# A change to a kernel

A Trainium2 kernel in raw Bass. Each change is traced through the code before it is run; then its result is given, and at the end why.

## The inputs

From the reference program:

~~~python
D_MODEL = 1024
BATCH = 1
SEQ = 512
DEPTH = 2
MIX_WIDTH = D_MODEL
MLA_HEADS = 8
MLA_NOPE_DIM = 64
MLA_ROPE_DIM = 32
MLA_V_DIM = 64
MLA_Q_LORA = 384
MLA_KV_LORA = 256
MLA_WIDTH = MLA_HEADS * MLA_V_DIM
ROPE_THETA = 10000.0
Q_BLOCK = 128
CONV_CH = MIX_WIDTH - MLA_WIDTH
CONV_GROUPS = 8
CONV_K = 31
IN_COLS = MLA_Q_LORA + MLA_KV_LORA + MLA_ROPE_DIM + 2 * CONV_CH
D_FF = 2816
FFN_CONV_K = 3
EPS = 1e-6
DEPTH_2 = 1
HEAD_DIM = 64
N_HEADS = D_MODEL // HEAD_DIM
NSA_HEADS = N_HEADS // 2
SWA_HEADS = N_HEADS - NSA_HEADS
NSA_KV = 2
NSA_GROUP = NSA_HEADS // NSA_KV
SWA_KV = 2
SWA_GROUP = SWA_HEADS // SWA_KV
MIX_WIDTH_2 = (NSA_HEADS + SWA_HEADS) * HEAD_DIM
SWA_WINDOW = 128
NSA_WINDOW = 512
CMP_LEN = 32
CMP_STRIDE = 16
CMP_HIDDEN = 256
SLC_BLOCK = 64
SLC_TOPK = 16
NSA_BRANCHES = 3
BAND_QBLOCK = 128
SLC_QCHUNK = 64
CONV_WIDTH = 3
RMS_EPS = 1e-6
NEG = -1e30
BIG = 1e9
IN_WIDTH = int(sum(IN_SIZES))
IN_SPLITS = [int(v) for v in np.cumsum(IN_SIZES)[:-1]]
def setup_inputs(seed=0):
    out = dict(first_inputs(seed))
    for name, value in second_inputs(seed + 1).items():
        if name != "x":
            out[name + "_2"] = value
    return out
def setup_inputs(seed=0):
    import zlib
    import numpy as np
    out = dict(_drawn_inputs(seed))
    spreads = {}
    factors = {'g_mix': 5.745,
     'g_q': 8.0,
     'g_kv': 8.0,
     'g_conv_ln': 4.236,
     'b_conv_ln': 3.011,
     'g_ffn': 3.615,
     'b_dw_ffn': 2.997,
     'swa_sinks_2': 5.153,
     'conv_b_2': 3.495,
     'b_dw_conv': 3.233}
    for name, (base, spread) in spreads.items():
        noise = np.random.default_rng([zlib.crc32(name.encode()), seed]).standard_normal(out[name].shape)
        drawn = base * np.exp(spread * noise) if base else spread * noise
        out[name] = __import__('jax').numpy.asarray(drawn.astype(out[name].dtype))
    for name, factor in factors.items():
        out[name] = (out[name] * factor).astype(out[name].dtype)
    return out
~~~

## The kernel

This version passes the check below. Parts that the changes do not touch are left out, as marked.

~~~python
import concourse.bass as bass
from concourse import mybir
from contextlib import ExitStack, contextmanager
import numpy as np
P = 128
D, SEQ, DEPTH = 1024, 512, 2
KD = D // P
NT = SEQ // P
EPS = 1e-6
H, NOPE, ROPE, VD = 8, 64, 32, 64
HQ = NOPE + ROPE
QL, KVL = 384, 256
KQ, KKV = QL // P, KVL // P
CCH = D - H * VD
KC = CCH // P
TAPS = 31
PAD = TAPS // 2
SCALE1 = HQ ** -0.5
FF = 2816
KF = FF // P
RAW = 4
SPL = 2
SLAB = 1024
S_IN = 0
S_UQ = S_IN + 2 * KC + KQ + KKV + 1
S_UKV = S_UQ + H // 2
S_O = S_UKV + 2
S_UP = S_O + KD
S_DN = S_UP + 2 * KF
DN_K = (6, 6, 5, 5)
SLABS = S_DN + 4 * KD
GROUPS = SLABS // RAW
assert SLABS % RAW == 0 and sum(DN_K) == KF
Q_VAR = KC + 1
Q_O = Q_VAR + KD
Q_DN = Q_O + KD + 1
IN_ORDER = [("a", 0), ("g", 0), ("a", 1), ("g", 1), ("c", 0), ("c", 1), ("c", 2), ("c", 3), ("c", 4),
            ("a", 2), ("g", 2), ("a", 3), ("g", 3), ("r", 0)]
I_CQ, I_CKV = 7, 9
O_ORDER = (6, 7, 0, 1, 2, 3, 4, 5)
C_GMIX, C_GFFN, C_GQ, C_GKV, C_BCONV, C_GLN, C_BLN, C_BFFN, C_W0 = 0, 8, 16, 19, 21, 25, 29, 33, 77
C_CONV = 128
TAPS_ALONE = 8
def tap_order():
    left = {c: 0 for c in range(KC)}
    order = [(0, k) for k in range(TAPS_ALONE)]
    left[0] = TAPS_ALONE
    for c in range(1, KC):
        while left[c - 1] < TAPS:
            order += [(c - 1, left[c - 1]), (c, left[c])]
            left[c - 1], left[c] = left[c - 1] + 1, left[c] + 1
    return order + [(KC - 1, k) for k in range(left[KC - 1], TAPS)]
TAP_ORDER = tap_order()
C_W1, C_W2 = 256, 300
C_GNX = 344
LCOLS = 384
C2 = LCOLS * DEPTH
H2, HD2, KV2 = 8, 64, 2
CL, CS, CHID = 32, 16, 256
NC = (SEQ - CL) // CS + 1
# ... lines 61 to 63 left out
ROPED = [("kc", 0, 512), ("ks", 0, 768), ("kw", 0, 1024), ("kx", 0, 1816)] + \
    [("qn", j, j * P) for j in range(4)] + [("qx", j, 1304 + j * P) for j in range(4)]
T_ORDER = [("vc", 0, 640)] + ROPED
NG = 3 * H2
VG_COLS = ((0, 896, 128), (128, 1152, 128 + NG), (256 + NG, 1944, 128))
VG, VG_K = 384 + NG, 2
S2_V = len(T_ORDER)
S2_CMP = S2_V + KD // VG_K
JS = CL // 2
# ... lines 73 to 76 left out
SC_CMP, SC_SLC, SC_WIN, SC_SWA = range(4)
PAIRS = H2 // 2
def nsa_units(c):
    return [(b, c, t) for t in range(NT) for b in (SC_SLC, SC_WIN)]
UNITS = nsa_units(0) + nsa_units(1) + [(SC_SWA, c, t) for c in range(PAIRS) for t in range(NT)] + nsa_units(2) + nsa_units(3)
CHUNKS = [(SC_WIN, 0), (SC_WIN, 1)] + [(SC_SWA, c) for c in range(PAIRS)] + [(SC_WIN, 2), (SC_WIN, 3)]
U_MID = 4 * NT + PAIRS * NT
def keys_of(b, t):
    return (max(0, t - 1), min(2, t + 1)) if b == SC_SWA else (0, t + 1)
HALVES = [0]
for _b, _c, _t in UNITS:
    HALVES.append(HALVES[-1] + (keys_of(_b, _t)[1] + 1) // 2)
K_EYE, K_SWAP, K_DIAG, K_PREV, K_CMP, K_ROWV, K_INVF, K_TURN, K_SIGN, K_COS, K_SIN = (
    0, 128, 256, 384, 512, 512 + NT * NC, 637, 638, 639, 640, 1152)
KCOLS = 1664
class Tally:
    def __init__(self, sem, before, per):
        self.sem, self.before, self.per = sem, before, per
    def at(self, layer, n):
        return layer * self.per + (n + self.before)
class Link:
    def __init__(self, eng, sem):
        self.eng, self.sem, self.base, self.n, self.total = eng, sem, 0, 0, 0
    def __call__(self, ins):
        self.n += 1
        self.total += 1
        ins.then_inc(self.sem, 1)
        self.eng.wait_ge(self.sem, self.base + self.n)
    @contextmanager
    def loop(self, trips, per):
        outer, before = self.base + self.n, self.total
        with self.eng.Fori(0, trips) as i:
            self.base, self.n = i * per + outer, 0
            yield i
            assert self.total - before == per, (self.total - before, per)
        self.base, self.n, self.total = outer + trips * per, 0, before + trips * per
def build(nc, A, out):
    f32, f32r, bf16, i32 = mybir.dt.float32, mybir.dt.float32r, mybir.dt.bfloat16, mybir.dt.int32
    ALU, ACT, AX = mybir.AluOpType, mybir.ActivationFunctionType, mybir.AxisListType
    ctx = ExitStack()
    with ctx:
        def sb(name, shape, dt=f32):
            return ctx.enter_context(nc.sbuf_tensor(name, shape, dt))
        def sem(name):
            return ctx.enter_context(nc.semaphore(name))
        x = sb("x", [P, KD, SEQ])
        H_HI = -(-nc.sbuf_base // 32) * 32
        h_hi = sb("h_hi", [P, KD, SEQ], f32r)
        h_lo = sb("h_lo", [P, KD, SEQ], f32r)
# ... lines 126 to 128 left out
        const = sb("const", [P, KCOLS])
# ... lines 130 to 137 left out
        tz = sb("tz", [P, 4, SEQ])
# ... lines 139 to 148 left out
        gates = sb("gates", [P, NT * NG])
# ... lines 150 to 154 left out
        ARENA = 88 * 1024
        A0 = -(-nc.sbuf_base // 128) * 128
        sb("arena", [P, ARENA // 4 + 32])
        def at(name, shape, off, dt=f32):
            n = int(np.prod(shape[1:])) * 4
            assert off + n <= ARENA, (name, off + n)
            return nc.alloc_sbuf_tensor_at(name, shape, dt, offset=A0 + off)
        KB = 1024
# ... lines 163 to 175 left out
        qT = at("qT", [P, H, SEQ], 30 * KB)
        kT = at("kT", [P, H, SEQ], 46 * KB)
        vN = at("vN", [P, NT, H * VD], 62 * KB)
        yq = at("yq", [P, KC, 2, SEQ], 30 * KB, f32r)
        uq = at("uq", [P, KC, 2, SEQ], 46 * KB, f32r)
        u_pad = at("u_pad", [P, KC, SEQ + 2 * PAD], 70 * KB)
        cacc = at("cacc", [P, KC, SEQ], 79 * KB)
        a_hi = at("a_hi", [P, KF, SEQ], 0, f32r)
        a_lo = at("a_lo", [P, KF, SEQ], 44 * KB, f32r)
        qn = at("qn", [P, 4, SEQ], 0)
        qx = at("qx", [P, 4, SEQ], 8 * KB)
        k2 = {n: at(f"k2_{n}", [P, KV2, SEQ], (16 + 4 * i) * KB) for i, n in enumerate(("ks", "kw", "kx"))}
        kc_rot = at("kc_rot", [P, SEQ], 28 * KB)
        vc_raw = at("vc_raw", [P, SEQ], 30 * KB)
        v2 = at("v2", [P, NT, 3 * P], 32 * KB)
        ct_all = at("ct_all", [P, PAIRS, NT, 2, P], 38 * KB)
        yw = at("yw", [P, PAIRS, SEQ], 38 * KB)
        yn = at("yn", [P, PAIRS, SEQ], 74 * KB)
        xe = at("xe", [P, 2, JS + 1, 64], 56 * KB)
        xe_hi = at("xe_hi", [P, 2, JS + 1, 64], 38 * KB, f32r)
        xe_lo = at("xe_lo", [P, 2, JS + 1, 64], 47 * KB, f32r)
        hidc = at("hidc", [P, 2, CHID], 65 * KB)
        pr2 = at("pr2", [P, 3, 2, SEQ], 54 * KB)
        pt2 = at("pt2", [P, 2, 2 * NT, P], 66 * KB)
        cs = at("cs", [P, 2, NT * PAIRS, NC], 28 * KB)
        mixp = at("mixp", [P, KD, SEQ], 0)
        mix = at("mix", [P, KD, SEQ], 68 * KB)
        hid = at("hid", [P, 4, 2 * NC], 84 * KB)
        kcT = at("kcT", [P, 2 * NC], 85 * KB)
        vcn = at("vcn", [P, KV2 * HD2], 85 * KB + 512)
        w2k = at("w2k", [P, 2, 2 * HD2], 86 * KB)
        w2v = at("w2v", [P, 2, HD2], 87 * KB)
        mixg = nc.alloc_sbuf_tensor_at("mixg", [P, KD, SEQ], f32, offset=H_HI)
        x_out = nc.alloc_sbuf_tensor_at("x_out", [P, NT, D], f32, offset=H_HI + KD * SEQ * 4)
        bank = [ctx.enter_context(nc.psum_tensor(f"bank{i}", [P, SEQ], f32)) for i in range(8)]
        STAT = bank[7]
        C_B, CT_B = (bank[4], bank[5]), (bank[6], bank[7])
        S2_B = ((bank[0], bank[1]), (bank[2], bank[3]))
        S_B, T_B, O_B = ((bank[4], bank[5]), (bank[2], bank[7])), (bank[6], bank[0]), (bank[1], bank[3])
        OUT_B = ((0, 1), (2, 3), (4, 6), (0, 1))
        OUT_T = ((1, 4), (2, 5), (3, 6), (7, 8))
        UQ_B, K_B, V_B = ((0, 1), (2, 3), (4, 5), (0, 6)), (4, 2), (0, 1, 3, 6)
        raw_ready = [sem(f"raw_ready{i}") for i in range(RAW)]
        def tally(name, before=0, per=0):
            return Tally(sem(name), before, per)
        hi_ready = tally("hi_ready", 0, SLABS)
        lo_ready = tally("lo_ready", RAW, SLABS)
        slab_used = tally("slab_used", 0, SLABS)
        loaded = [sem(f"loaded{i}") for i in range(3)]
        x_loaded = [sem(f"x_loaded{t}") for t in range(NT)]
        rows_ready = [sem(f"rows_ready{i}") for i in range(DEPTH + 1)]
        in_done = tally("in_done")
# ... lines 228 to 259 left out
        ST, SU = H * NT, H // 2 * NT
# ... lines 261 to 288 left out
        rc_done = tally("rc_done")
        sw_done = tally("sw_done")
        rope_done = tally("rope_done")
        v2_done, gate_done = tally("v2_done"), tally("gate_done")
# ... lines 293 to 304 left out
        def kview(ap):
            return ap.rearrange("l (k p) n -> p (l k) n", p=P)
        d_in, d_uq, d_ukv, d_o, d_up, d_dn = (kview(A[n]) for n in ("w_in", "w_uq", "w_ukv", "w_o", "w_up", "w_down"))
        d_in2, d_out2, d_up2, d_dn2 = (kview(A[n]) for n in ("w_in_2", "w_out_2", "w_up_2", "w_down_2"))
        def rows_of(ap):
            return ap.rearrange("(r c) -> r c", c=P)
        ROWS = [[] for _ in range(DEPTH + 1)]
        def put(c, src):
            assert c % P + src.shape[0] <= P
            ROWS[c // LCOLS].append((rows[c % P:c % P + src.shape[0], c // P, :], src))
# ... lines 315 to 330 left out
        JOINED = (S_IN + IN_ORDER.index(("c", 0)), S_O + 5)
        def slot(n0, k, n):
            return raw[:, n0 % RAW, 0:k * n].rearrange("p (k n) -> p k n", k=k)
        def parts(n0, k, n):
            return tuple(w[:, n0 % SPL, 0:k * n].rearrange("p (k n) -> p k n", k=k) for w in (w_hi, w_lo))
# ... lines 336 to 357 left out
        def _(sp):
            def load(g, n0, dst, src):
                if n0 not in JOINED or isinstance(g, int):
                    sp.wait_ge(lo_ready.sem, g * RAW + (n0 + (n0 + 1 in JOINED and not isinstance(g, int)) - RAW + 1 + lo_ready.before))
                sp.dma_start(dst, src).then_inc(raw_ready[n0 % RAW], 16)
            def load_up(g, s0, i, src, k0):
                for s in range(4):
                    load(g, s0 + s, slot(s0 + s, KD, P),
                         src[:, bass.ds(k0, KD), bass.ds(i * (2 * P) + (s // 2 * P + s % 2 * FF), P)])
            def load_down(g, s0, i, src, k0):
                for s in range(8):
                    load(g, s0 + s, slot(s0 + s, DN_K[s % 4], P),
                         src[:, bass.ds(k0 + sum(DN_K[:s % 4]), DN_K[s % 4]), bass.ds(i * (2 * P) + s // 4 * P, P)])
            sp.dma_start(pos_i[:, :], A["positions"].to_broadcast([P, SEQ])).then_inc(loaded[2], 16)
            sp.dma_start(const[:, 0:K_COS], A["consts"][:, 0:K_COS]).then_inc(loaded[0], 16)
            for t in range(NT):
                sp.dma_start(x_in[:, t, :], A["x"][0, t * P:(t + 1) * P, :]).then_inc(x_loaded[t], 16)
            sp.dma_start(const[:, K_COS:], A["consts"][:, K_COS:]).then_inc(loaded[1], 16)
            sp.wait_ge(fixed_p.sem, 1)
            for b in range(1, DEPTH + 1):
                for dst, src in ROWS[b]:
                    sp.dma_start(dst, src).then_inc(rows_ready[b], 16)
            sp.dma_start(sinks[:, :], A["swa_sinks_2"].to_broadcast([P, H2])).then_inc(sinks_ready, 16)
            with sp.Fori(0, DEPTH) as L:
# ... lines 382 to 413 left out
            for dst, t in ((w2k[:, :, 0:HD2], 0), (w2k[:, :, HD2:], 0), (w2v[:, :, :], 1)):
                sp.dma_start(dst, A["cmp_w2_2"][0, t].rearrange("(m p) n -> p m n", p=P)).then_inc(w2_ready, 16)
            for t in range(2):
                for q in range(JS // 4):
# ... lines 418 to 431 left out
        def _(pe):
            mm = nc.tensor.matmul
            def mm3(o, w, m, start, stop):
                (wh, wl), (mh, ml) = w, m
                mm(o, wh, mh, start=start, stop=False)
                mm(o, wh, ml, start=False, stop=False)
                return mm(o, wl, mh, start=False, stop=stop)
            def slab_ready(g, n0):
                pe.wait_ge(lo_ready.sem, g * RAW + (n0 + 1 + lo_ready.before))
            def sums_latent(L, c0, n, n_free):
                pe.wait_ge(ve_done.sem, ve_done.at(L, 1))
                pe.wait_ge(rstd_done.sem, rstd_done.at(L, n_free))
                mm(STAT[:, :], ones[0:n, :], zr[0:n, 1, :], start=True, stop=False)
                pe.wait_ge(csq_done.sem, csq_done.at(L, c0 + n))
                for c in range(c0, c0 + n):
                    last = mm(STAT[:, :], ones[:, :], csq[:, c % 4, :], start=False, stop=c == c0 + n - 1)
                last.then_inc(stat_done.sem, 1)
            def sums(L, n_ready, n_free):
                pe.wait_ge(ssq_done.sem, ssq_done.at(L, n_ready - 1))
                if n_free is not None:
                    pe.wait_ge(rstd_done.sem, rstd_done.at(L, n_free))
                mm(STAT[:, :], ones[:, :], ssq[:, :], start=True, stop=False)
                pe.wait_ge(ssq_done.sem, ssq_done.at(L, n_ready))
                mm(STAT[:, :], ones[:, :], sq[:, :], start=False, stop=True).then_inc(stat_done.sem, 1)
            def turn_rows(b):
                pe.wait_ge(rows_ready[b], 16 * len(ROWS[b]))
                for q in range(3):
                    last = nc.tensor.transpose(bank[4 + b][:, q * P:(q + 1) * P], rows[:, 3 * b + q, :], eye)
                last.then_inc(setup_t.sem, 1)
# ... lines 461 to 473 left out
            def up_slab(g, L, i, s, s0, order, k0, between=None):
                slab_ready(g, s0 + s)
                pe.wait_ge(z_done.sem, z_done.at(L, i * 4 + (s - 3)))
                w = parts(s0 + s, KD, P)
                for n, k in enumerate(order):
                    if k0 is not None:
                        pe.wait_ge(op_lo.sem, op_lo.at(L, k0 + n + 1))
                    last = mm3(bank[s][:, :], (w[0][:, k, :], w[1][:, k, :]), (h_hi[:, k, :], h_lo[:, k, :]),
                               n == 0, n == KD - 1)
                last.then_inc(slab_used.sem, 1)
            def up(g, L, i, s0, order):
                for s in range(4):
                    up_slab(g, L, i, s, s0, order, None)
            def down(g, L, i, s0, xn, behind=None):
                for s in range(8):
                    m = s // 4
                    slab_ready(g, s0 + s)
                    if s % 4 == 0:
                        pe.wait_ge(x_done.sem, x_done.at(L, i * 2 + (xn + m - 1)))
                    kk = sum(DN_K[:s % 4])
                    pe.wait_ge(al_done.sem, al_done.at(L, kk + DN_K[s % 4]))
                    w = parts(s0 + s, DN_K[s % 4], P)
                    for k in range(DN_K[s % 4]):
                        last = mm3(bank[4 + m][:, :], (w[0][:, k, :], w[1][:, k, :]),
                                   (a_hi[:, kk + k, :], a_lo[:, kk + k, :]), kk + k == 0, kk + k == KF - 1)
                    last.then_inc(slab_used.sem, 1)
                    if behind:
                        behind(s)
            with pe.Fori(0, DEPTH) as L:
# ... lines 503 to 552 left out
                def scores(u):
# ... lines 554 to 564 left out
                    for e in range(2):
                        mm(S_B[u % 2][e][:, :], qT[0:HQ, 2 * c + e, t * P:(t + 1) * P], kT[0:HQ, 2 * c + e, :],
                           start=True, stop=True).then_inc(s_done.sem, 1)
                scores(0)
                pe.wait_ge(qn_done.sem, qn_done.at(L, H))
# ... lines 570 to 594 left out
                def values(u):
                    c, t = divmod(u, NT)
                    if c >= 2 and t == 0:
                        pe.wait_ge(y_lo.sem, y_lo.at(L, c - 1))
                    pe.wait_ge(pt_done.sem, pt_done.at(L, 2 * (u + 1)))
                    for k in range(NT):
                        for e in range(2):
                            h = 2 * c + e
                            last = mm(O_B[c % 2][e * VD:(e + 1) * VD, t * P:(t + 1) * P], vN[:, k, h * VD:(h + 1) * VD],
                                      pt[:, u % 2, 2 * k + e, :], start=k == 0, stop=k == NT - 1)
                    last.then_inc(o_done.sem, 1)
# ... lines 606 to 612 left out
                def wo(m, z, k0, k1):
                    n0 = S_O + 4 * z + (m // 2 if z == 0 else O_ORDER.index(m) // 2)
                    w = parts(n0, KC, 2 * P)
                    for k in range(k0, k1):
                        kk = KC * z + k
                        last = mm3(bank[m][:, :], [p[:, k, m % 2 * P:(m % 2 + 1) * P] for p in w],
                                   [(uq if z else yq)[:, k, x, :] for x in range(2)], kk == 0, kk == KD - 1)
                    return last
# ... lines 621 to 651 left out
                        last = wo(m, 1, k, k + 1)
                    last.then_inc(o_even.sem if i % 2 == 0 else slab_used.sem, 1)
                up_slab(g, L, 0, 0, S_UP, O_ORDER, KQ + KKV)
                pe.wait_ge(ssq_done.sem, ssq_done.at(L, Q_O))
                pe.wait_ge(rstd_done.sem, rstd_done.at(L, 4))
                mm(STAT[:, :], ones[:, :], ssq[:, :], start=True, stop=False)
                pe.wait_ge(xs_done.sem, xs_done.at(L, KD))
                mm(STAT[:, :], ones[:, :], tz[:, (KD - 1) % 4, :], start=False, stop=True).then_inc(stat_done.sem, 1)
                for s in range(1, 4):
                    up_slab(g, L, 0, s, S_UP, O_ORDER, None)
                with pe.Fori(1, KF // 2) as i:
                    up(g + i, L, i, S_UP, O_ORDER)
                with pe.Fori(0, KD // 2) as i:
                    down(g + i * 2, L, i, S_DN, KD)
            N = DEPTH
            def swap_halves(r):
                pe.wait_ge(rc_done.sem, r + 2)
                if r >= 2:
                    pe.wait_ge(rope_done.sem, r - 1)
                mm(bank[4 + r % 2][:, :], const[:, K_SWAP:K_SWAP + P], tz[:, r % 2, :], start=True, stop=True)\
                    .then_inc(sw_done.sem, 1)
            for i in range(len(T_ORDER)):
                slab_ready(G2, i)
                if i >= 4:
                    pe.wait_ge(rc_done.sem, i - 3)
                w = parts(i, KD, P)
                for k in range(KD):
                    if i == 0:
                        pe.wait_ge(op_lo.sem, op_lo.at(N, k + 1 - KD))
                    last = mm3(bank[i % 4][:, :], (w[0][:, k, :], w[1][:, k, :]), (h_hi[:, k, :], h_lo[:, k, :]),
                               k == 0, k == KD - 1)
                last.then_inc(slab_used.sem, 1)
                if i == 0:
                    sums(N, 0, None)
                    pe.wait_ge(s2_done.sem, s2_done.at(N, 0))
                    mm(bank[6][:, :], ones[:, :], ssq2[:, :], start=True, stop=True).then_inc(stat_done.sem, 1)
                if i >= 2:
                    swap_halves(i - 2)
                if i == 5:
                    pe.wait_ge(rr_done.sem, 1)
                    for t in range(NT):
                        last = mm(bank[6][:, t:t + 1], zr[0:1, 0, t * P:(t + 1) * P], ones[0:1, 0:1], start=True, stop=True)
                    last.then_inc(rcol_mm.sem, 1)
            swap_halves(len(ROPED) - 1)
            for i in range(KD // VG_K):
                slab_ready(G2, S2_V + i)
                w = parts(S2_V + i, VG_K, VG)
                for t in range(NT):
                    tok = slice(t * P, (t + 1) * P)
                    for kk in range(VG_K):
                        k = i * VG_K + kk
                        last = mm3(bank[t][:, 0:VG], (h_hi[:, k, tok], h_lo[:, k, tok]),
                                   (w[0][:, kk, :], w[1][:, kk, :]), k == 0, k == KD - 1)
                last.then_inc(slab_used.sem, 1)
            def cmp_hidden(t):
                pe.wait_ge(xe_l.sem, t + 1)
                for q in range(JS // 4):
                    n0 = S2_CMP + t * (JS // 4) + q
                    slab_ready(G2, n0)
                    w = parts(n0, 4, CHID)
                    for jj in range(4):
                        j = 4 * q + jj
                        last = mm3(bank[6 + t][:, 0:CHID], [z[:, t, j:j + 2, :].rearrange("p a c -> p (a c)") for z in (xe_hi, xe_lo)],
                                   [z[:, jj, :] for z in w], j == 0, j == JS - 1)
                    last.then_inc(slab_used.sem, 1)
            def cmp_turn(t):
                pe.wait_ge(hidc_done.sem, t + 1)
                for m in range(2):
                    last = nc.tensor.transpose(bank[2 + t][:, m * 64:m * 64 + 2 * NC], hidc[0:2 * NC, t, m * P:(m + 1) * P],
                                               const[0:2 * NC, K_EYE:K_EYE + 2 * NC])
                last.then_inc(hid_t.sem, 1)
            cmp_hidden(0)
            cmp_hidden(1)
            pe.wait_ge(v2_done.sem, 2 * NT)
            pe.wait_ge(gate_done.sem, NT)
            cmp_turn(0)
            cmp_turn(1)
            pe.wait_ge(w2_ready, 48)
            pe.wait_ge(rope_done.sem, len(ROPED))
            pe.wait_ge(hid_done.sem, 2)
            for m in range(2):
# ... lines 733 to 740 left out
            def half(h):
                return slice(h % 2 * HD2, (h % 2 + 1) * HD2)
# ... lines 743 to 751 left out
            def cmp_turned(n):
                e, t = divmod(n, NT)
                pe.wait_ge(coef_done.sem, e + 1)
                if n >= 2:
                    pe.wait_ge(ct_done.sem, n - 1)
                for c in range(PAIRS):
                    last = nc.tensor.transpose(CT_B[n % 2][0:NC, c * P:(c + 1) * P], cs[:, e, t * PAIRS + c, :], eye)
                last.then_inc(ct_mm.sem, 1)
# ... lines 760 to 825 left out
            def out_part(m, z, k0, k1):
                w = parts(S2_O + 4 * z + (m // 2 if z == 0 else O_ORDER.index(m) // 2), PAIRS, 2 * P)
                for k in range(k0, k1):
                    kk = k if z else PAIRS + k
                    last = mm3(bank[m][:, :], [p[:, k, m % 2 * P:(m % 2 + 1) * P] for p in w],
                               (h_hi[:, kk, :], h_lo[:, kk, :]), z == 0 and k == 0, z == 1 and k == PAIRS - 1)
                return last
# ... lines 833 to 876 left out
            def turn_x(n):
                t, b = divmod(n, 2)
                if n >= 4:
                    pe.wait_ge(xt_done.sem, n - 3)
                for c in range(4):
                    last = nc.tensor.transpose(bank[n % 4][:, c * P:(c + 1) * P], x[:, 4 * b + c, t * P:(t + 1) * P], eye)
                last.then_inc(xt_t.sem, 1)
# ... lines 884 to 887 left out
            def turn_mix(t, c):
                return nc.tensor.transpose(bank[OUT_B[t][c // 4]][:, c % 4 * P:(c % 4 + 1) * P], mixg[:, c, t * P:(t + 1) * P], eye)
            pe.wait_ge(mixg_done.sem, KD - 1)
            def turn_ahead(t):
                for c in range(KD - 1):
                    last = turn_mix(t, c)
                    if c == 3:
                        last.then_inc(out_t.sem, 1)
# ... lines 896 to 915 left out
        def _(act):
            A_ = nc.scalar.activation
            link = Link(act, act_link)
            act.wait_ge(fixed_p.sem, 1)
            for dst, src in ROWS[0]:
                act.dma_start(dst, src).then_inc(rows_ready[0], 16)
            def split(L, g, n0):
                act.wait_ge(raw_ready[n0 % RAW], (g + (n0 // RAW + 1)) * 16)
                if isinstance(g, int) and g == G2 and S2_V <= n0 < S2_CMP:
                    act.wait_ge(vg_ready[n0 % RAW], 16 * (len(VG_COLS) - 1))
                if not isinstance(g, int) and S_UKV <= n0 < S_O:
                    act.wait_ge(ukv_ready[n0 - S_UKV], (L + 1) * 16)
                if n0 >= SPL:
                    act.wait_ge(slab_used.sem, g * RAW + (n0 - SPL + 1))
                for dst, src in split_aps(g, n0):
                    last = A_(dst(w_hi), src(raw), ACT.Copy)
                last.then_inc(hi_ready.sem, 1)
            def log_exp_table():
                nc.scalar.preload_act_table_set("natural_log_exp_and_others")
            def inv_root(L, n_stat, n, width, table=False, eps=True):
                if table:
                    log_exp_table()
                act.wait_ge(stat_done.sem, stat_done.at(L, n_stat))
                link(A_(rstd[:, n % 2, :], STAT[:, :], ACT.Ln, bias=epsc[:, :] if eps else 0.0, scale=1.0 / width))
                A_(rstd[:, n % 2, :], rstd[:, n % 2, :], ACT.Exp, scale=-0.5).then_inc(rstd_done.sem, 1)
            def op_high(L, n, dst, c):
                act.wait_ge(op_f.sem, op_f.at(L, n + 1))
                A_(dst, tz[:, c % 4, :], ACT.Copy).then_inc(op_hi.sem, 1)
            def gain_high(L, n_x, m, gain):
                act.wait_ge(x_done.sem, x_done.at(L, n_x))
                A_(h_hi[:, m, :], x[:, m, :], ACT.Copy, scale=gain).then_inc(op_hi.sem, 1)
            def col_rows(b, n_turn):
                act.wait_ge(setup_t.sem, n_turn)
                A_(cols[:, b * LCOLS:(b + 1) * LCOLS], bank[4 + b][:, 0:LCOLS], ACT.Copy).then_inc(cols_done.sem, 1)
# ... lines 950 to 963 left out
            for c in range(KD):
                if c == KD // 2:
                    split(0, 0, 0)
                act.wait_ge(x_done.sem, c + 1)
                A_(h_hi[:, c, :], x[:, c, :], ACT.Copy, scale=cols[:, C_GMIX + c:C_GMIX + c + 1]).then_inc(op_hi.sem, 1)
            split(0, 0, 1)
            A_(lc[:, :], cols[:, 0:LCOLS], ACT.Copy).then_inc(lc_done.sem, 1)
# ... lines 971 to 973 left out
            def up(g, L, i, s0, c_w1, c_b, fn):
                for j in range(2):
                    for s in (2 * j, 2 * j + 1):
# ... lines 977 to 980 left out
                        ch = i * 2 + (j + (s % 2) * KF)
                        A_(tz[:, s, :], zr[:, s % 2, :], ACT.Identity, bias=c_b(ch), scale=c_w1(ch)).then_inc(z1_done.sem, 1)
                    act.wait_ge(z_done.sem, z_done.at(L, i * 4 + (2 * j + 1)))
                    A_(tz[:, 2 * j, :], tz[:, 2 * j, :], fn).then_inc(g_done.sem, 1)
                    act.wait_ge(af_done.sem, af_done.at(L, i * 2 + (j + 1)))
                    A_(a_hi[:, bass.ds(i * 2 + j, 1), :], tz[:, 2 * j + 1:2 * j + 2, :], ACT.Copy).then_inc(ah_done.sem, 1)
            with link.loop(DEPTH, 5) as L:
                g = L * GROUPS
                for i, (kind, j) in enumerate(IN_ORDER):
                    split(L, g, S_IN + i + SPL)
                    if i == 0:
                        act.wait_ge(stat_done.sem, stat_done.at(L, 1))
                        act.wait_ge(s2_done.sem, s2_done.at(L, 0))
                        link(A_(zr[:, 1, :], STAT[:, :], ACT.Ln, bias=epsc[:, :], scale=1.0 / D))
                        A_(zr[:, 0, :], zr[:, 1, :], ACT.Exp, scale=-0.5).then_inc(rstd_done.sem, 1)
                        A_(zr[:, 1, :], zr[:, 1, :], ACT.Exp, bias=lneb[:, :]).then_inc(ve_done.sem, 1)
                    if kind == "c":
                        act.wait_ge(slab_used.sem, g * RAW + (S_IN + i + 1))
                    if kind == "g":
                        act.wait_ge(gr_done.sem, gr_done.at(L, j + 1))
                        A_(tz[:, j % 2, :], tz[:, j % 2, :], ACT.Sigmoid).then_inc(sig_done.sem, 1)
                        if j == KC - 1:
                            log_exp_table()
# ... lines 1004 to 1023 left out
                def spread_rope(a, b):
                    A_(kT[64:96, a:b, :], kT[64:96, 0:1, :].to_broadcast([32, b - a, SEQ]), ACT.Copy).then_inc(kr_spread.sem, 1)
# ... lines 1026 to 1037 left out
                def normalise(u):
                    act.wait_ge(r_done.sem, r_done.at(L, u + 1))
                    for e in range(2):
                        st = 2 * (u % 4) + e
                        A_(pr[:, u % 3, e, :], pr[:, u % 3, e, :], ACT.Copy, scale=rinv[:, st:st + 1]).then_inc(p_done.sem, 1)
                def attend(s):
                    if s < SU:
# ... lines 1045 to 1107 left out
                with act.Fori(0, KD // 2) as i:
                    for s in range(8):
                        split(L, g + i * 2, S_DN + s + SPL)
                        if s % 4 == 3:
                            m = s // 4
                            xm = x[:, bass.ds(i * 2 + m, 1), :]
                            act.wait_ge(x_done.sem, x_done.at(L, i * 2 + (KD + m + 1)))
                            A_(h_hi[:, bass.ds(i * 2 + m, 1), :], xm, ACT.Copy, scale=lc[:, bass.ds(i * 2 + (m + C_GNX), 1)])\
                                .then_inc(op_hi.sem, 1)
                            act.wait_ge(s2_done.sem, s2_done.at(L, i * 2 + (m - 1)))
                            A_(zr[:, m:m + 1, :], xm, ACT.Square, scale=cols[:, bass.ds(i * 2 + (m + C2_FIN), 1)]).then_inc(xf_done.sem, 1)
                act.wait_ge(gfa_done.sem, 1)
                act.wait_ge(op_lo.sem, op_lo.at(L, KQ + KKV + 2 * KD))
                A_(lc[:, :], cols[:, bass.ds((L + 1) * LCOLS, LCOLS)], ACT.Copy).then_inc(lc_done.sem, 1)
                log_exp_table()
            N = DEPTH
            def squares_ring(nx, gains):
                for c in range(KD):
                    act.wait_ge(x_done.sem, x_done.at(N, nx + c + 1))
                    if c >= 4:
                        act.wait_ge(xsq_used.sem, c - 3)
                    A_(xsq[:, c % 4, :], x[:, c, :], ACT.Square).then_inc(xsq_done.sem, 1)
                    gain_high(N, nx + c + 1, c, cols[:, gains + c:gains + c + 1])
            def step2(n0):
                split(N, G2, n0 + SPL)
                act.wait_ge(slab_used.sem, G2 * RAW + n0 + 1)
            for i, (kind, j, _) in enumerate(T_ORDER):
                step2(i)
                if i >= 3:
                    act.wait_ge(rope_done.sem, i - 2)
                dst = vc_raw[:, :] if kind == "vc" else tz[:, (i - 1) % 2, :]
                A_(dst, bank[i % 4][:, :], ACT.Copy, scale=HD2 ** -0.5 if kind[0] == "q" else 1.0).then_inc(rc_done.sem, 1)
                if i == 0:
                    inv_root(N, 1, 0, D)
                if i == 1:
                    act.wait_ge(m2_done.sem, 1)
                    link(A_(zr[:, 1, :], zr[:, 0, :], ACT.Ln, bias=epsc[:, :], scale=1.0 / D))
                    A_(zr[:, 1, :], zr[:, 1, :], ACT.Exp, scale=-0.5).then_inc(rstd_done.sem, 1)
                if i == 6:
                    act.wait_ge(rcol_mm.sem, 1)
                    A_(r_in[:, :], bank[6][:, 0:NT], ACT.Copy).then_inc(rcol_done.sem, 1)
                if i in (4, 5):
                    t = i - 4
                    act.wait_ge(xe_f.sem, t + 1)
                    A_(xe_hi[:, t, :, :], xe[:, t, :, :], ACT.Copy).then_inc(xe_h.sem, 1)
            for i in range(KD // VG_K):
                step2(S2_V + i)
            act.wait_ge(rcol_done.sem, 1)
            for t in range(NT):
                r = r_in[:, t:t + 1]
                A_(v2[:, t, 0:2 * P], bank[t][:, 0:2 * P], ACT.Copy, scale=r).then_inc(v2_done.sem, 1)
                A_(v2[:, t, 2 * P:3 * P], bank[t][:, 2 * P + NG:VG], ACT.Copy, scale=r).then_inc(v2_done.sem, 1)
            for t in range(NT):
                A_(gates[:, t * NG:(t + 1) * NG], bank[t][:, 2 * P:2 * P + NG], ACT.Sigmoid,
                   scale=r_in[:, t:t + 1]).then_inc(gate_done.sem, 1)
            for t in range(2):
                for q in range(JS // 4):
                    step2(S2_CMP + t * (JS // 4) + q)
                A_(hidc[0:2 * NC, t, :], bank[6 + t][0:2 * NC, 0:CHID], ACT.Gelu_apprx_tanh).then_inc(hidc_done.sem, 1)
            log_exp_table()
            for t in range(2):
                act.wait_ge(hid_t.sem, t + 1)
                for m in range(2):
                    A_(hid[:, 2 * t + m, :], bank[2 + t][:, m * 64:m * 64 + 2 * NC], ACT.Copy).then_inc(hid_done.sem, 1)
            act.wait_ge(kv_mm.sem, 1)
            A_(kcT[:, :], bank[4][:, 0:2 * NC], ACT.Copy).then_inc(kv_done.sem, 1)
            act.wait_ge(kv_mm.sem, 2)
            A_(vcn[0:NC, :], bank[5][0:NC, 0:KV2 * HD2], ACT.Copy).then_inc(kv_done.sem, 1)
            for e in range(2):
                act.wait_ge(cs_sub.sem, e + 1)
                A_(cs[:, e, :, :], cs[:, e, :, :], ACT.Exp).then_inc(cs_exp.sem, 1)
            for s in range(len(UNITS) + 2):
                if s < len(UNITS):
                    b, c, t = UNITS[s]
                    n = keys_of(b, t)[1] * P + (b == SC_SWA)
# ... lines 1183 to 1220 left out
            for i, m in enumerate(O_ORDER):
# ... lines 1222 to 1227 left out
                act.wait_ge(mix_done.sem, i + 1)
                A_(mixp[:, m, :], mix[:, m, :], ACT.Copy, scale=cols[:, C2_APOST + m:C2_APOST + m + 1]).then_inc(mixp_done.sem, 1)
            inv_root(N, 5, 0, D)
            squares_ring(KD, C2_FPRE)
# ... lines 1232 to 1248 left out
            link(A_(r_in[:, :], STAT[:, 0:NT], ACT.Ln, bias=epsc[:, :], scale=1.0 / D))
            A_(r_in[:, :], r_in[:, :], ACT.Exp, scale=-0.5).then_inc(col_root.sem, 1)
        @block.vector
        def _(dve):
            v = nc.vector
            link = Link(dve, dve_link)
            def col(c):
                return lc[:, c:c + 1]
            def split(g, n0):
                dve.wait_ge(hi_ready.sem, g * RAW + (n0 + 1))
                for dst, src in split_aps(g, n0):
                    last = v.tensor_tensor(dst(w_lo), src(raw), dst(w_hi).bitcast(f32), ALU.subtract)
                last.then_inc(lo_ready.sem, 1)
# ... lines 1262 to 1307 left out
            def low_in(c):
                dve.wait_ge(op_hi.sem, c + 1)
                v.scalar_tensor_tensor(h_lo[:, c, :], x[:, c, :], cols[:, C_GMIX + c:C_GMIX + c + 1], h_hi[:, c, :].bitcast(f32),
                                       ALU.mult, ALU.subtract).then_inc(op_lo.sem, 1)
# ... lines 1312 to 1363 left out
            with link.loop(DEPTH, 2 + KC + H // 2 + 2 * KF) as L:
# ... lines 1365 to 1424 left out
                def inverse(u):
                    st = 2 * (u % 4)
                    dve.wait_ge(e_done.sem, e_done.at(L, 2 * (u + 1)))
                    v.reciprocal(rinv[:, st:st + 2], rsum[:, st:st + 2]).then_inc(r_done.sem, 1)
                def attend(s):
                    if s < SU:
                        for e in range(2):
                            st = 2 * (s % 4) + e
                            dve.wait_ge(s_done.sem, s_done.at(L, 2 * s + e + 1))
                            v.tensor_reduce(nmax[:, st:st + 1], S_B[s % 2][e][:, :], AX.X, ALU.max, negate=True).then_inc(nm_done.sem, 1)
                    if 2 <= s <= SU:
                        inverse(s - 1)
                    if s >= NT + 4 and (s - 4) % NT == 0:
                        c = (s - 4) // NT - 1
                        dve.wait_ge(y_hi.sem, y_hi.at(L, c + 1))
                        v.tensor_tensor(yq[:, c, 1, :], O_B[c % 2][:, :], yq[:, c, 0, :].bitcast(f32), ALU.subtract).then_inc(y_lo.sem, 1)
# ... lines 1441 to 1469 left out
                def low(i):
                    n = KQ + KKV + i
                    dve.wait_ge(op_hi.sem, op_hi.at(L, n + 1))
                    m = O_ORDER[i]
                    v.scalar_tensor_tensor(h_lo[:, m, :], x[:, m, :], col(C_GFFN + m), h_hi[:, m, :].bitcast(f32),
                                           ALU.mult, ALU.subtract).then_inc(op_lo.sem, 1)
# ... lines 1476 to 1488 left out
                with dve.Fori(0, KD // 2) as i:
                    for s in range(8):
# ... lines 1491 to 1496 left out
                        if s % 4 == 3:
                            dve.wait_ge(op_hi.sem, op_hi.at(L, i * 2 + (KQ + KKV + KD + m + 1)))
                            v.scalar_tensor_tensor(h_lo[:, bass.ds(i * 2 + m, 1), :].rearrange("p a n -> p (a n)"),
                                                   x[:, bass.ds(i * 2 + m, 1), :].rearrange("p a n -> p (a n)"),
                                                   lc[:, bass.ds(i * 2 + (m + C_GNX), 1)],
                                                   h_hi[:, bass.ds(i * 2 + m, 1), :].rearrange("p a n -> p (a n)").bitcast(f32),
                                                   ALU.mult, ALU.subtract).then_inc(op_lo.sem, 1)
            N = DEPTH
# ... lines 1505 to 1511 left out
                v.memset(xe[:, t, 0:JS, 2 * NC:], 0.0)
                v.memset(xe[:, t, JS, :], 0.0).then_inc(xe_p.sem, 1)
                dve.wait_ge(xe_p.sem, t + 1)
                pe_cols = cols[:, C2_PE + t * JS:C2_PE + (t + 1) * JS].rearrange("p (j o) -> p j o", o=1)
                v.tensor_tensor(xe[:, t, 0:JS, 0:2 * NC], xe[:, t, 0:JS, 0:2 * NC], pe_cols.to_broadcast([P, JS, 2 * NC]),
                                ALU.add).then_inc(xe_f.sem, 1)
            def blocks_low(t):
                dve.wait_ge(xe_h.sem, t + 1)
                v.tensor_tensor(xe_lo[:, t, :, :], xe[:, t, :, :], xe_hi[:, t, :, :].bitcast(f32), ALU.subtract)\
                    .then_inc(xe_l.sem, 1)
            dve.wait_ge(loaded[1], 16)
            def rope(r):
                kind, j, _ = ROPED[r]
                dve.wait_ge(sw_done.sem, r + 1)
                v.tensor_tensor(tz[:, 2, :], tz[:, r % 2, :], const[:, K_COS:K_COS + SEQ], ALU.mult)
                link(v.tensor_tensor(tz[:, 3, :], bank[4 + r % 2][:, :], const[:, K_SIN:K_SIN + SEQ], ALU.mult))
                if kind[0] == "q":
                    outs = [((qn if kind == "qn" else qx)[:, j, :], slice(0, P))]
                elif kind == "kc":
                    outs = [(kc_rot[:, :], slice(0, P))]
                else:
                    outs = [(k2[kind][o * 64:(o + 1) * 64, hd, :], slice(hd * 64, (hd + 1) * 64))
                            for hd in range(KV2) for o in range(2)]
                for o, part in outs:
                    last = v.tensor_tensor(o, tz[part, 2, :], tz[part, 3, :], ALU.add)
                last.then_inc(rope_done.sem, 1)
                dve.wait_ge(rope_done.sem, r + 1)
            for i in range(len(T_ORDER)):
                split(G2, i + SPL)
                if i == 0:
                    dve.wait_ge(rstd_done.sem, rstd_done.at(N, 1))
# ... lines 1543 to 1545 left out
                if i == 1:
                    dve.wait_ge(rstd_done.sem, rstd_done.at(N, 2))
                    v.tensor_tensor(zr[:, 0, :], rstd[:, 0, :], zr[:, 1, :], ALU.mult).then_inc(rr_done.sem, 1)
                    dve.wait_ge(rr_done.sem, 1)
                    for k in (K_COS, K_SIN):
                        last = v.tensor_tensor(const[:, k:k + SEQ], const[:, k:k + SEQ], zr[:, 0, :], ALU.mult)
                    link(last)
                if i == 3:
                    dve.wait_ge(rc_done.sem, 1)
                    link(v.tensor_tensor(vc_raw[:, :], vc_raw[:, :], zr[:, 0, :], ALU.mult))
                if 3 <= i < 3 + KD:
# ... lines 1557 to 1603 left out
            def evict(i):
                b, c = CHUNKS[i]
                dve.wait_ge(o_done.sem, o_done.at(N, UNITS.index((b, c, NT - 1)) + 1))
                v.tensor_copy((yw if b == SC_SWA else yn)[:, c, :], bank[6 + i % 2][:, :]).then_inc(y_done.sem, 1)
            def op_first(n, src, gcol, rn, slot):
                v.scalar_tensor_tensor(tz[:, slot, :], src, cols[:, gcol:gcol + 1], rstd[:, rn, :],
                                       ALU.mult, ALU.mult).then_inc(op_f.sem, 1)
            def op_low(n, c, slot):
                dve.wait_ge(op_hi.sem, op_hi.at(N, n + 1))
                v.tensor_tensor(h_lo[:, c, :], tz[:, slot, :], h_hi[:, c, :].bitcast(f32), ALU.subtract).then_inc(op_lo.sem, 1)
            for s in range(len(UNITS) + 4):
                if s >= 4:
# ... lines 1616 to 1618 left out
                if s < len(UNITS):
                    b, c, t = UNITS[s]
                    n = keys_of(b, t)[1] * P + (b == SC_SWA)
                    for e in range(2):
                        st = 2 * (s % 4) + e
                        dve.wait_ge(s_done.sem, s_done.at(N, 2 * s + e + 1))
                        v.tensor_reduce(nmax[:, st:st + 1], S2_B[s % 2][e][:, 0:n], AX.X, ALU.max, negate=True).then_inc(nm_done.sem, 1)
                if s == 0:
                    cmp_back()
# ... lines 1628 to 1687 left out
        def _(pool):
# ... lines 1689 to 1691 left out
            def zero(L, stat):
                if stat is not None:
                    pool.wait_ge(stat_done.sem, stat_done.at(L, stat))
                one = ones[:, 0:1].to_broadcast([P, SEQ])
                p.tensor_tensor(ssq[:, :], one, one, ALU.subtract).then_inc(ssq_done.sem, 1)
            def square(chunk, n):
                pool.wait_ge(ssq_done.sem, n)
                link(p.tensor_tensor(sq[:, :], chunk, chunk, ALU.mult))
                p.tensor_tensor(ssq[:, :], ssq[:, :], sq[:, :], ALU.add).then_inc(ssq_done.sem, 1)
            def square_last(chunk, n):
                pool.wait_ge(ssq_done.sem, n)
                p.tensor_tensor(sq[:, :], chunk, chunk, ALU.mult).then_inc(ssq_done.sem, 1)
            def squares(L, n0, count, chunk, ready, stat):
                zero(L, stat)
                for c in range(count):
                    ready(c)
                    (square if c < count - 1 else square_last)(chunk(c), ssq_done.at(L, n0 + c))
            def scaled(L, i, m):
                pool.wait_ge(xf_done.sem, xf_done.at(L, i * 2 + (m + 1)))
                pool.wait_ge(s2_done.sem, s2_done.at(L, i * 2 + m))
                p.tensor_tensor(ssq2[:, :], ssq2[:, :], zr[:, m, :], ALU.add).then_inc(s2_done.sem, 1)
# ... lines 1713 to 1738 left out
            N = DEPTH
# ... lines 1740 to 1745 left out
_INS = ["x", "positions", "g_mix", "w_in", "g_q", "w_uq", "g_kv", "w_ukv", "w_dw_conv", "b_dw_conv", "g_conv_ln",
# ... lines 1747 to 1750 left out
def constants():
# ... lines 1752 to 1763 left out
    k[:, K_INVF] = np.tile(inv, 8)
# ... lines 1765 to 1770 left out
    a = np.arange(SEQ, dtype=np.float32)[None, :] * np.tile(inv, P // half)[:, None]
# ... lines 1772 to 1774 left out
def kernel(**inputs):
    import concourse.bacc as bacc
    from concourse.bass_utils import run_bass_kernel_spmd
    nc = bacc.Bacc("TRN2", target_bir_lowering=False, num_devices=1)
    arrays = {n: np.ascontiguousarray(inputs[n]) for n in _INS}
    arrays["consts"] = constants()
    aps = {n: nc.dram_tensor(f"in_{n}", a.shape, mybir.dt.from_np(a.dtype), kind="ExternalInput").ap()
           for n, a in arrays.items()}
    out = nc.dram_tensor("out", (1, SEQ, D), mybir.dt.float32, kind="ExternalOutput").ap()
    build(nc, aps, out)
    r = run_bass_kernel_spmd(nc, [{f"in_{n}": a for n, a in arrays.items()}], core_ids=[0])
    return r.results[0]["out"]
~~~

## The check

Each version is built for the chip and then run in the instruction-level simulator with its race detector on. The run must end, and the outputs must be finite and agree with the reference within bounds. A version can fail by a data race, a semaphore race, a deadlock, NaN or inf, wrong values, a read of memory that it has not written, or a refusal by the build. The simulator fills memory that was never written with NaN and refuses most reads of bytes that still belong to an earlier tile.

## Change 1, to the kernel above

~~~diff
--- before.py
+++ after.py
@@ -188,6 +188,7 @@
         kc_rot = at("kc_rot", [P, SEQ], 28 * KB)
         vc_raw = at("vc_raw", [P, SEQ], 30 * KB)
         v2 = at("v2", [P, NT, 3 * P], 32 * KB)
+        swapped = at("swapped", [P, 2, SEQ], 68 * KB)
         ct_all = at("ct_all", [P, PAIRS, NT, 2, P], 38 * KB)
         yw = at("yw", [P, PAIRS, SEQ], 38 * KB)
         yn = at("yn", [P, PAIRS, SEQ], 74 * KB)
@@ -209,6 +210,7 @@
         x_out = nc.alloc_sbuf_tensor_at("x_out", [P, NT, D], f32, offset=H_HI + KD * SEQ * 4)
         bank = [ctx.enter_context(nc.psum_tensor(f"bank{i}", [P, SEQ], f32)) for i in range(8)]
         STAT = bank[7]
+        VG_B = bank[4], bank[5], bank[1], bank[2]
         C_B, CT_B = (bank[4], bank[5]), (bank[6], bank[7])
         S2_B = ((bank[0], bank[1]), (bank[2], bank[3]))
         S_B, T_B, O_B = ((bank[4], bank[5]), (bank[2], bank[7])), (bank[6], bank[0]), (bank[1], bank[3])
@@ -664,16 +666,12 @@
                 with pe.Fori(0, KD // 2) as i:
                     down(g + i * 2, L, i, S_DN, KD)
             N = DEPTH
-            def swap_halves(r):
-                pe.wait_ge(rc_done.sem, r + 2)
-                if r >= 2:
-                    pe.wait_ge(rope_done.sem, r - 1)
-                mm(bank[4 + r % 2][:, :], const[:, K_SWAP:K_SWAP + P], tz[:, r % 2, :], start=True, stop=True)\
-                    .then_inc(sw_done.sem, 1)
             for i in range(len(T_ORDER)):
                 slab_ready(G2, i)
                 if i >= 4:
                     pe.wait_ge(rc_done.sem, i - 3)
+                if i >= 5:
+                    pe.wait_ge(sw_done.sem, i - 4)
                 w = parts(i, KD, P)
                 for k in range(KD):
                     if i == 0:
@@ -685,14 +683,12 @@
                     sums(N, 0, None)
                     pe.wait_ge(s2_done.sem, s2_done.at(N, 0))
                     mm(bank[6][:, :], ones[:, :], ssq2[:, :], start=True, stop=True).then_inc(stat_done.sem, 1)
-                if i >= 2:
-                    swap_halves(i - 2)
                 if i == 5:
                     pe.wait_ge(rr_done.sem, 1)
                     for t in range(NT):
                         last = mm(bank[6][:, t:t + 1], zr[0:1, 0, t * P:(t + 1) * P], ones[0:1, 0:1], start=True, stop=True)
                     last.then_inc(rcol_mm.sem, 1)
-            swap_halves(len(ROPED) - 1)
+            pe.wait_ge(sw_done.sem, len(ROPED) - 2)
             for i in range(KD // VG_K):
                 slab_ready(G2, S2_V + i)
                 w = parts(S2_V + i, VG_K, VG)
@@ -700,7 +696,7 @@
                     tok = slice(t * P, (t + 1) * P)
                     for kk in range(VG_K):
                         k = i * VG_K + kk
-                        last = mm3(bank[t][:, 0:VG], (h_hi[:, k, tok], h_lo[:, k, tok]),
+                        last = mm3(VG_B[t][:, 0:VG], (h_hi[:, k, tok], h_lo[:, k, tok]),
                                    (w[0][:, kk, :], w[1][:, kk, :]), k == 0, k == KD - 1)
                 last.then_inc(slab_used.sem, 1)
             def cmp_hidden(t):
@@ -1135,8 +1131,13 @@
                 step2(i)
                 if i >= 3:
                     act.wait_ge(rope_done.sem, i - 2)
+                sc = HD2 ** -0.5 if kind[0] == "q" else 1.0
                 dst = vc_raw[:, :] if kind == "vc" else tz[:, (i - 1) % 2, :]
-                A_(dst, bank[i % 4][:, :], ACT.Copy, scale=HD2 ** -0.5 if kind[0] == "q" else 1.0).then_inc(rc_done.sem, 1)
+                A_(dst, bank[i % 4][:, :], ACT.Copy, scale=sc).then_inc(rc_done.sem, 1)
+                for h in range(4 * (i > 0)):
+                    last = A_(swapped[h * 32:(h + 1) * 32, (i - 1) % 2, :], bank[i % 4][(h ^ 1) * 32:((h ^ 1) + 1) * 32, :], ACT.Copy, scale=sc)
+                if i > 0:
+                    last.then_inc(sw_done.sem, 1)
                 if i == 0:
                     inv_root(N, 1, 0, D)
                 if i == 1:
@@ -1155,10 +1156,10 @@
             act.wait_ge(rcol_done.sem, 1)
             for t in range(NT):
                 r = r_in[:, t:t + 1]
-                A_(v2[:, t, 0:2 * P], bank[t][:, 0:2 * P], ACT.Copy, scale=r).then_inc(v2_done.sem, 1)
-                A_(v2[:, t, 2 * P:3 * P], bank[t][:, 2 * P + NG:VG], ACT.Copy, scale=r).then_inc(v2_done.sem, 1)
+                A_(v2[:, t, 0:2 * P], VG_B[t][:, 0:2 * P], ACT.Copy, scale=r).then_inc(v2_done.sem, 1)
+                A_(v2[:, t, 2 * P:3 * P], VG_B[t][:, 2 * P + NG:VG], ACT.Copy, scale=r).then_inc(v2_done.sem, 1)
             for t in range(NT):
-                A_(gates[:, t * NG:(t + 1) * NG], bank[t][:, 2 * P:2 * P + NG], ACT.Sigmoid,
+                A_(gates[:, t * NG:(t + 1) * NG], VG_B[t][:, 2 * P:2 * P + NG], ACT.Sigmoid,
                    scale=r_in[:, t:t + 1]).then_inc(gate_done.sem, 1)
             for t in range(2):
                 for q in range(JS // 4):
@@ -1524,7 +1525,7 @@
                 kind, j, _ = ROPED[r]
                 dve.wait_ge(sw_done.sem, r + 1)
                 v.tensor_tensor(tz[:, 2, :], tz[:, r % 2, :], const[:, K_COS:K_COS + SEQ], ALU.mult)
-                link(v.tensor_tensor(tz[:, 3, :], bank[4 + r % 2][:, :], const[:, K_SIN:K_SIN + SEQ], ALU.mult))
+                link(v.tensor_tensor(tz[:, 3, :], swapped[:, r % 2, :], const[:, K_SIN:K_SIN + SEQ], ALU.mult))
                 if kind[0] == "q":
                     outs = [((qn if kind == "qn" else qx)[:, j, :], slice(0, P))]
                 elif kind == "kc":
~~~

### Trace

**1. The hunks.**
- `swapped`: new fp32 buffer [P, 2, 512] at arena offset 68 KB, 4096 bytes per partition (68–72 KB).
- `VG_B` names banks 4, 5, 1, 2.
- PE: `swap_halves` goes, with its waits on `rc_done` (r+2) and `rope_done` (r-1), its matmul into bank 4 + r%2, and its `sw_done` increment. The T_ORDER loop gains `sw_done >= i-4` for i >= 5, and after it comes `sw_done >= 10`.
- The VG matmuls move from banks 0–3 to `VG_B`.
- ACT: for i > 0, four 32-partition copies go from bank[i%4] to `swapped`, the last incrementing `sw_done`. The v2 and gates reads move to `VG_B`.
- DVE: `rope` reads `swapped[:, r % 2, :]` in place of bank 4 + r%2.

**2. Counts.** ROPED has 4 + 4 + 4 = 12 entries, so T_ORDER has 13 (i = 0..12). `sw_done` rises once for each i = 1..12, 12 in all, as before. `rope(r)` waits for r+1, which is the increment of ACT step i = r+1. That step writes slot (i-1)%2 = r%2, the slot that `rope` reads. Only ACT now raises this semaphore in the printed lines.

**3. Does `sw_done` also cover tz?** `rope(r)` reads `tz[:, r % 2, :]`, written by the ACT copy that increments `rc_done`, and no wait on `rc_done` stands there. The four quadrant copies follow it on ScalarE, and the last carries the increment. The Trainium skill's PSUM page calls the ScalarE queue strict FIFO and says that an increment attached to an engine instruction fires on completion. The increment of the fourth copy therefore follows the tz copy and the first three. Closed.

**4. Is the permutation right?** h = 0,1,2,3 reads quadrant 1,0,3,2. Destination partitions 0–31 get bank rows 32–63, 32–63 get 0–31, 64–95 get 96–127, and 96–127 get 64–95. That swaps the 32-row halves in each 64-row head. All 128 rows are written. `sc` is HD2**-0.5 for q and 1.0 otherwise, the scale the matmul used to receive through tz. The printed part of `constants` tiles by `P // half`. Whether K_SWAP held a sign is in omitted lines. Its name and the separate K_SIN table fit a plain swap, but that stays unproved.

**5. Reuse of a swapped slot.** ACT at step i overwrites the slot that `rope(i-3)` read. Step 3: slot 0, last read by `rope(0)`, wait `rope_done >= 1`. Step 7: slot 0, `rope(4)`, wait 5. Step 12: slot 1, `rope(9)`, wait 10. The multiply reading `swapped` is inside `link(...)`, before the add that increments `rope_done`. Steps 1 and 2 are the first writes of the two slots. The new copies stand after this wait, so it closes the reuse.

**6. Reuse of banks in T_ORDER.** PE step i writes bank i%4, last used by step i-4. Step 4: bank 0, step 0 made no swapped copy, and `rc_done >= 1` is enough. Step 5: bank 1, `rc_done >= 2` and `sw_done >= 1`, which is step 1's last quadrant copy. Step 8: bank 0, `sw_done >= 4`, step 4. Step 12: bank 0, `sw_done >= 8`, step 8. Every reader is covered.

**7. The VG banks.** When the VG loop starts, bank 1 was last used by step 9, bank 2 by step 10, bank 3 by step 11, bank 0 by step 12. VG writes 4, 5, 1, 2. `sw_done >= 10` means that step 10's copies are complete, and step 9's before them. Banks 3 and 0 may still be read by ACT, but VG does not touch them. Is anything still reading banks 4 and 5 from `down`? PE at i = 0 waits for `op_lo.at(N, k+1-KD)` up to `at(N, 0)`. Each low part of h comes after `op_hi`, which comes after `x_done`, the eviction of those banks. `rope` no longer reads 4 or 5. Each VG output is 408 fp32, 1632 bytes, within one 2 KiB bank, and the four accumulation groups lie in four different banks.

**8. After VG.** v2 and gates read VG_B[t] after `step2(S2_V+i)` has waited for `slab_used` through the last VG slab. `cmp_turn` writes banks 2 and 3 after `v2_done >= 8` and `gate_done >= 4`. Bank 2 is VG_B[3], whose gates read is the fourth. Bank 3's last reader is ACT step 11, earlier in the same FIFO. The kv matmuls target banks 4 and 5 according to their readers, and those VG reads ended at the same two waits. Bank 0, reused by the scores, had its last read in ACT step 12, also before `gate_done`. The change strands no bank reader.

**9. Waits lost with `swap_halves`.** Its `rc_done` and `rope_done` waits guarded tz being written and banks 4/5 being read by DVE. PE no longer reads tz there. Was anything else leaning on them? `cmp_hidden(0)` overwrites bank 6, read by ACT at i = 6 for `r_in`. Its `slab_ready` needs an ACT split issued after i = 6. Bank 7's read in `inv_root` is at i = 0, earlier still. `pe.wait_ge(rope_done.sem, len(ROPED))` remains before the kv work.

**10. Arena bytes at 68–72 KB.** Older occupants are `vN` (62–70), `u_pad` (from 70) and `a_lo` (44–88). The last PE reads of `a_lo` are in `down`. ACT's first swapped write follows `step2(1)`, which waits for `slab_used >= G2*RAW + 2`, the end of PE step 1. The PSUM page says matmuls complete in program order, so those reads are over. Among buffers alive with `swapped`, `xe` spans 56–64.5 KB, `hidc` 65–67, `xe_lo` 47–55.5, `v2` 32–38, `hid` starts at 84. No overlap. Later, `pt2` spans 66–74 and `mix` starts at 68. Probability transposes come from PE after its wait `rope_done >= 12`, so no `pt2` content can be copied before the last rope read. The spans of the omitted buffers of lines 163–175 cannot be checked.

**11. Deadlock?** PE step i now needs ACT step i-4, the same step that `rc_done >= i-3` names. The wait for 10 needs ACT step 10, hence `rope(7)`, whose own wait needs only ACT step 8. Formerly `swap_halves(11)` demanded `rc_done >= 13`, a later point. `rope(r)` now depends on ACT step r+1, which the old route needed as well, plus PE step r+2. Every new edge is no stronger than an old one, so no cycle appears.

**12. Operand rules.** ScalarE may read fp32 PSUM and write SBUF. The starts are 0/32/64/96 with 32 partitions each, and partitions come from dim 0. The Trainium skill does not say that input and output must start together on ScalarE. The DVE multiply has both SBUF inputs at partition 0, so the different-quadrant hazard of its VectorE page is absent. The new buffer ends at 72 KB, inside the `at` assertion of 88 KB.

**13. Forecast.** No fault follows from the printed lines. The riskiest new access is ACT's late read of bank[i%4] against PE's rewrite four steps on. `pe.wait_ge(sw_done.sem, i - 4)` closes it in the loop, and `sw_done >= 10` closes it before VG. The remaining doubt is a sign inside K_SWAP and unseen arena tenants. A pass is expected.

Verdict before the run: it passes the check (chance of passing: 88 in 100).

### Result

The version passed the check. It also gave the right result on a Trainium2 chip.

## Why change 1 passed

A near version failed with a data race:

~~~text
PsumBankConflict: PSUM bank conflict (core 0): Activation READ(bank0) and the earlier PE WRITE(bank0) both use PSUM bank 0, partitions 0-31, and nothing orders them: the earlier instruction is PE instruction #5440 and engine Activation is only synchronized with PE instructions through #5434.
Prior Instruction I-2990 :  PE Matmult out=[dt.float32@bank0_set:[[512, 128], [1, 408]]] in=[dt.float32r@w_hi_set+1432:[[2048, 128], [1, 408]], dt.float32r@h_lo_set+512:[[4096, 128], [1, 128]]] start_tensor_calc=False stop_tensor_calc=False tile_size=(128, 128) tile_position=(0, 0) 
[cut]
~~~

From that version to this one:

~~~diff
--- before.py
+++ after.py
@@ -211,4 +211,5 @@
         bank = [ctx.enter_context(nc.psum_tensor(f"bank{i}", [P, SEQ], f32)) for i in range(8)]
         STAT = bank[7]
+        VG_B = bank[4], bank[5], bank[1], bank[2]
         C_B, CT_B = (bank[4], bank[5]), (bank[6], bank[7])
         S2_B = ((bank[0], bank[1]), (bank[2], bank[3]))
@@ -688,4 +689,5 @@
                         last = mm(bank[6][:, t:t + 1], zr[0:1, 0, t * P:(t + 1) * P], ones[0:1, 0:1], start=True, stop=True)
                     last.then_inc(rcol_mm.sem, 1)
+            pe.wait_ge(sw_done.sem, len(ROPED) - 2)
             for i in range(KD // VG_K):
                 slab_ready(G2, S2_V + i)
@@ -695,5 +697,5 @@
                     for kk in range(VG_K):
                         k = i * VG_K + kk
-                        last = mm3(bank[t][:, 0:VG], (h_hi[:, k, tok], h_lo[:, k, tok]),
+                        last = mm3(VG_B[t][:, 0:VG], (h_hi[:, k, tok], h_lo[:, k, tok]),
                                    (w[0][:, kk, :], w[1][:, kk, :]), k == 0, k == KD - 1)
                 last.then_inc(slab_used.sem, 1)
@@ -1155,8 +1157,8 @@
             for t in range(NT):
                 r = r_in[:, t:t + 1]
-                A_(v2[:, t, 0:2 * P], bank[t][:, 0:2 * P], ACT.Copy, scale=r).then_inc(v2_done.sem, 1)
-                A_(v2[:, t, 2 * P:3 * P], bank[t][:, 2 * P + NG:VG], ACT.Copy, scale=r).then_inc(v2_done.sem, 1)
+                A_(v2[:, t, 0:2 * P], VG_B[t][:, 0:2 * P], ACT.Copy, scale=r).then_inc(v2_done.sem, 1)
+                A_(v2[:, t, 2 * P:3 * P], VG_B[t][:, 2 * P + NG:VG], ACT.Copy, scale=r).then_inc(v2_done.sem, 1)
             for t in range(NT):
-                A_(gates[:, t * NG:(t + 1) * NG], bank[t][:, 2 * P:2 * P + NG], ACT.Sigmoid,
+                A_(gates[:, t * NG:(t + 1) * NG], VG_B[t][:, 2 * P:2 * P + NG], ACT.Sigmoid,
                    scale=r_in[:, t:t + 1]).then_inc(gate_done.sem, 1)
             for t in range(2):
~~~

The easiest place to break is the handover from the T_ORDER loop to the VG matmuls. ACT step 12 reads `bank[0]` and step 11 reads `bank[3]`. In the old kernel `swap_halves(len(ROPED) - 1)` waited for `rc_done` 13, so every such read was over before VG wrote. The change removes that wait.

The near version still wrote `bank[t][:, 0:VG]`. Its message names a PE write of 408 columns to bank 0. Its operands, `w_hi` offset 1432 = 1024 + 408 and `h_lo` offset 512, fit slab 13 (slot 1), kk = 1, t = 0: the sixth VG matmul, six past #5434. The Activation read is likely the tz copy of step 12, which reads all of `bank[0]` ahead of the quadrant copies. `slab_ready(G2, 13)` does not cover it: slab 13 is split in `step2(11)`, before step 12's reads.

`VG_B = bank[4], bank[5], bank[1], bank[2]` avoids banks 0 and 3. The last readers of banks 1 and 2 are ACT steps 9 and 10, covered by `pe.wait_ge(sw_done.sem, len(ROPED) - 2)`, value 10. `slab_ready` for slab 13 appears to cover them too, since `step2(11)` follows step 10 on ACT; removing the wait is not run. The rule against unordered sharing of a bank and quadrant is in the PSUM page and the message.

The trace in hindsight. The forecast was right. Step 7 decided it: "Banks 3 and 0 may still be read by ACT, but VG does not touch them", and bank 0 of that pair is the one the near version's message names; bank 3 is not shown to clash.

Step 9 is incomplete: it lists tz and banks 4/5 as what the removed waits guarded, and omits that `rc_done` 13 also kept VG off banks 0 and 3. Step 3 takes completion order from a page that states strict FIFO; both runs agree with it but do not prove the general rule.

The right result settles step 4's sign doubt for these inputs. The pass shows no clash in step 10's unseen arena tenants in this run. Steps 4, 8 and 10 leaned partly on left-out lines.

To carry over. When a matmul and its waits are removed from a PE stream, list which PSUM readers on other engines those waits also covered, and check each bank that the next PE loop writes against its last reader.
